# A change to a kernel

A Trainium2 kernel in raw Bass. Each change is traced through the code before it is run; then its result is given, and at the end why.

## The inputs

From the reference program:

~~~python
D_MODEL = 1024
BATCH = 1
SEQ = 512
DEPTH = 1
GROUP_HEADS = 4
HEAD_DIM = 64
GROUP_WIDTH = GROUP_HEADS * HEAD_DIM
N_GROUPS = 4
D_MIX = N_GROUPS * GROUP_WIDTH
IN_SIZES = (GROUP_WIDTH, GROUP_WIDTH, GROUP_WIDTH, GROUP_WIDTH, GROUP_HEADS, GROUP_HEADS, GROUP_WIDTH, GROUP_WIDTH, GROUP_WIDTH, GROUP_WIDTH, GROUP_WIDTH, GROUP_WIDTH, GROUP_WIDTH, GROUP_WIDTH, GROUP_WIDTH, GROUP_WIDTH)
N_IN = sum(IN_SIZES)
MLSTM_F_OFFSET = 4 * GROUP_WIDTH + GROUP_HEADS
MLSTM_CHUNK = 64
HGRN_CHUNK = 64
SCONV_WIDTH = 3
MOBA_BLOCK = 256
MOBA_TOPK = 3
MOBA_QCHUNK = 32
REL_BUCKETS = 32
REL_MAX_DIST = 128
N_MEM = 256
CROSS_HEADS = 4
CROSS_HEAD_DIM = 128
CROSS_WIDTH = CROSS_HEADS * CROSS_HEAD_DIM
D_FF = 2816
FFN_CONV_WIDTH = 3
RMS_EPS = 1e-6
NEG_BIG = -1e30
DEPTH_2 = 2
A_Q_HEADS = 8
A_KV_HEADS = 2
A_GROUP = A_Q_HEADS // A_KV_HEADS
A_WINDOW = 128
A_BLOCK = 128
B_HEADS = 8
GRID_W = 64
NA_KH = 8
NA_KW = 16
RET_HEADS = 8
RET_DK = D_MODEL // RET_HEADS
RET_CHUNK = 128
def setup_inputs(seed=0):
    out = dict(first_inputs(seed))
    for name, value in second_inputs(seed + 1).items():
        if name != "x":
            out[name + "_2"] = value
    return out
def setup_inputs(seed=0):
    import zlib
    import numpy as np
    out = dict(_drawn_inputs(seed))
    spreads = {}
    factors = {'mlstm_norm': 3.037,
     'hgrn_norm': 2.92,
     'ffn_conv_b': 8.0,
     'attn_norm_e_2': 8.0,
     'q_norm_a_2': 8.0,
     'k_norm_a_2': 8.0,
     'sink_a_2': 6.083,
     'q_norm_b_2': 8.0,
     'k_norm_b_2': 8.0,
     'rpb_b_2': 8.0,
     'ret_norm_o_2': 4.645,
     'ret_gn_o_2': 8.0,
     'mlp_norm_2': 3.254}
    for name, (base, spread) in spreads.items():
        noise = np.random.default_rng([zlib.crc32(name.encode()), seed]).standard_normal(out[name].shape)
        drawn = base * np.exp(spread * noise) if base else spread * noise
        out[name] = jnp.asarray(drawn.astype(out[name].dtype))
    for name, factor in factors.items():
        out[name] = (out[name] * factor).astype(out[name].dtype)
    return out
~~~

## The kernel

This version passes the check below. Parts that the changes do not touch are left out, as marked.

~~~python
from contextlib import ExitStack
import numpy as np
import concourse.bass as bass
from concourse import mybir
F32 = mybir.dt.float32
F32R = mybir.dt.float32r
U32 = mybir.dt.uint32
ALU = mybir.AluOpType
ACT = mybir.ActivationFunctionType
AX_X = mybir.AxisListType.X
AX_XY = mybir.AxisListType.XY
P = 128
D = 1024
KT = D // P
N = 512
T = N // P
M = 256
HD = 64
G = 256
FF1 = 2816
NEG = -1.0e30
LEAST = -3.0e38
# ... lines 23 to 29 left out
U_EVEN_IN = 18
# ... lines 31 to 33 left out
KV_EARLY = 6
# ... lines 35 to 55 left out
FIRST = {}
_n = 0
for _name, _count in ORDER:
    FIRST[_name] = _n
    _n += _count
UNITS = _n
RING = 4
FILL_START, FILL_LEVELS, FILL_MLSTM = 3, (0, 1, 2, 3, 4, 5), 5
W_IN_P = 28
FIRST_BLOCKS = (22, 23, 24, 25, 20, 21, 26, 27)
LATER_BLOCKS = tuple(range(0, 20))
assert FILL_START + 2 * len(FILL_LEVELS) + FILL_MLSTM == len(LATER_BLOCKS)
PCOL = {}
# ... lines 69 to 75 left out
    PCOL[_name] = _c
    _c += _w
PARAMS = _c
# ... lines 79 to 123 left out
def build(nc, x_in, mem_in, w_in, par_in, con_in, moba_in, alibi_in, na_in, dist_in, out):
    with ExitStack() as ctx:
        def sb(name, shape, dt=F32):
            return ctx.enter_context(nc.sbuf_tensor(name, shape, dt))
        def sem(name):
            return ctx.enter_context(nc.semaphore(name))
        gemm_ps = ctx.enter_context(nc.psum_tensor("gemm_ps", [P, 2, N], F32))
        score_ps = ctx.enter_context(nc.psum_tensor("score_ps", [P, 2, N], F32))
        turn_ps = ctx.enter_context(nc.psum_tensor("turn_ps", [P, 2, N], F32))
        out_ps = ctx.enter_context(nc.psum_tensor("out_ps", [P, 2, N], F32))
        x = sb("x", [P, KT, N])
        xh = sb("xh", [P, KT, N], F32R)
        xl = sb("xl", [P, KT, N], F32R)
# ... lines 137 to 141 left out
        y_all = sb("y_all", [P, (KT + 1) * N])
        y = y_all[:, :].rearrange("p (b n) -> p b n", n=N)
        y_r = nc.alloc_sbuf_tensor_at("y_r", [P, KT * N], F32R, offset=y_at)
        par = sb("par", [P, PARAMS])
        con = sb("con", [P, CONSTS])
        eps = sb("eps", [P, 4])
        small = sb("small", [P, 64])
        sq = sb("sq", [P, 2, N])
        rstd = sb("rstd", [P, N])
        tmp = sb("tmp", [P, 2, N])
# ... lines 152 to 155 left out
        def region(first, blocks, dt=F32):
# ... lines 157 to 160 left out
        ident = c_("ident", P)
        ones = c_("ones", P)
        def p_(name, i, p0=0, p1=P):
            return par[p0:p1, PCOL[name] + i:PCOL[name] + i + 1]
        proj1 = region(0, W_IN_P)
        M_Q, M_K, M_V, M_O, C_B, C_C, C_H, A_Q, A_K, A_V, H_Q, H_F, H_I, H_G = range(0, W_IN_P, 2)
        edge = region(28, 4)
        conv_padded = arena[:, 24 * N:25 * N + 4]
        values1 = arena[:, 32 * N:34 * N].rearrange("p (t c) -> p t c", c=G)
# ... lines 170 to 173 left out
        moba_bias = region(8, 4)
# ... lines 175 to 179 left out
        E_AQ, E_AK, E_AV, E_BQ, E_BK, E_BV = 0, 4, 5, 6, 10, 14
        proj2 = region(0, U_EVEN_IN)
        values_a = arena[:, 18 * N:19 * N].rearrange("p (t c) -> p t c", c=P)
        values_b = arena[:, 19 * N:23 * N].rearrange("p (t c) -> p t c", c=4 * P)
        alibi = arena[:, 23 * N:29 * N].rearrange("p (h k) -> p h k", h=8)
        na_all = arena[:, 29 * N:43 * N]
        na_bias = [na_all[:, 0:8 * 256].rearrange("p (h k) -> p h k", h=8),
                   na_all[:, 8 * 256:8 * 640].rearrange("p (h k) -> p h k", h=8),
                   na_all[:, 8 * 640:8 * 896].rearrange("p (h k) -> p h k", h=8)]
        na_bias = [na_bias[0], na_bias[1], na_bias[1], na_bias[2]]
# ... lines 190 to 200 left out
        def memory_unit(u):
            return FIRST["memory0"] + u if u < KV_EARLY else FIRST["memory1"] + u - KV_EARLY
        def later_unit(i):
            return FIRST["in"] + 1 + len(FIRST_BLOCKS) + i
# ... lines 205 to 259 stand in the diff
        cross_v = arena[:, 13 * N:15 * N].rearrange("p (t c) -> p t c", c=N)
        mem_raw = arena[:, 20 * N:24 * N].rearrange("p (b m) -> p b m", m=M)
        mem_h = arena_r[:, 36 * N:40 * N].rearrange("p (b m) -> p b m", m=M)
        mem_l = arena_r[:, 0:4 * N].rearrange("p (b m) -> p b m", m=M)
# ... lines 264 to 283 left out
        dve_step = sem("dve_step")
# ... lines 285 to 298 left out
        values_free = sem("values_free")
        scores_ready = sem("scores_ready")
        scores_used = sem("scores_used")
        logits_ready = sem("logits_ready")
        exp_ready = sem("exp_ready")
        probs_ready = sem("probs_ready")
        probs_turned = sem("probs_turned")
        probs_copied = sem("probs_copied")
        keys_ready = sem("keys_ready")
        item_done = sem("item_done")
        high_ready = sem("high_ready")
        group_used = sem("group_used")
# ... lines 311 to 338 left out
            def take(s, by=1):
                taken[s] = taken.get(s, 0) + by
                eng.wait_ge(s, taken[s])
# ... lines 342 to 375 left out
        def _(pe):
            take, taken = counter(pe)
            meetings, blocks_split = [0], [0]
            def meet():
                meetings[0] += 1
                pe.drain().then_inc(at_pe, 1)
                pe.wait_ge(at_act, meetings[0])
                pe.wait_ge(at_dve, meetings[0])
# ... lines 384 to 397 left out
            def unit(n, h, l, nkt=KT, width=N):
                pe.wait_ge(unit_split, n + 1)
                if n >= 2:
                    pe.wait_ge(emptied, n - 1)
                products(n, nkt, h, l, width)
# ... lines 403 to 413 left out
            def units(n0, count, h, l, nkt=KT, width=N, fresh=False, summing=False):
                if fresh:
                    pe.wait_ge(unit_split, n0 + 1)
                    if n0 >= 2:
                        pe.wait_ge(emptied, n0 - 1)
# ... lines 419 to 463 left out
            def turn_values(blocks):
                for i, a in enumerate(blocks):
                    if i >= 2:
                        take(copied_v)
                    for t in range(a.shape[1] // P):
# ... lines 469 to 479 stand in the diff
                    take(probs_ready)
                    for c in range(it["nk"] // P):
                        m = pe.transpose(turn_ps[:, i % 2, c * P:(c + 1) * P], y[:, i % 3, c * P:(c + 1) * P],
                                         ident)
                    m.then_inc(probs_turned, 1)
                def values(i, it):
# ... lines 486 to 492 stand in the diff
                                      stop=(c == chunks - 1))
                    m.then_inc(item_done, 1)
                n = len(items)
                for i in range(n + 3):
                    if i < n:
                        scores(i, items[i])
                    if 2 <= i < n + 2:
# ... lines 500 to 509 stand in the diff
                                 values1[:, j, h * HD:(h + 1) * HD], w[:, j * N + j * P:(j + 1) * N], **flags)
            filled = [0]
            def fill(count=1):
                for _ in range(count):
                    unit(later_unit(filled[0]), xh, xl)
                    filled[0] += 1
            def mlstm():
# ... lines 517 to 525 left out
                for h in range(4):
                    w = weights[h % 2]
                    kb = (M_K if h % 2 else M_V) + h // 2
# ... lines 529 to 534 left out
                    for j in range(T + 2):
                        if j < T:
                            if h > 0 or j >= 2:
                                take(scores_used)
                            pe.matmul(score_ps[:, j % 2, j * P:N], proj1[:, kb, j * P:(j + 1) * P],
                                      proj1[:, M_Q + h // 2, j * P:N], start=True, stop=True).then_inc(scores_ready, 1)
# ... lines 541 to 551 left out
            def hgrn():
# ... lines 553 to 556 left out
                for b in range(2):
# ... lines 558 to 566 left out
                    for lev in range(len(LEVELS) + 1):
                        take(level_ready)
                        for s in range(2):
# ... lines 570 to 575 left out
                            m.then_inc(scores_ready, 1)
# ... lines 577 to 583 left out
            def retention(h, s):
                v0, v1 = (head_in[h % 2][:, b, :] for b in (2, 3))
                def scores(j):
                    for i, (kp, qp) in enumerate(((0, 0), (0, 1), (1, 0))):
                        m = pe.matmul(score_ps[:, j % 2, :], ret_qk[kp][:, 1, j * P:(j + 1) * P], ret_qk[qp][:, 0, :],
                                      start=(i == 0), stop=(i == 2))
                    m.then_inc(scores_ready, 1)
                def values(j):
                    take(weights_ready)
                    for c in range(2):
                        for i, (vp, wp) in enumerate(((0, 0), (0, 1), (1, 0))):
                            m = pe.matmul(out_ps[:, c, :], values_hl[vp][:, j, c * P:(c + 1) * P], ret_w[wp][:, j, :],
                                          start=(j == 0 and i == 0), stop=(j == T - 1 and i == 2))
                    if j == T - 1:
                        m.then_inc(weights_used, 1)
# ... lines 599 to 621 left out
                elif s == 4:
                    take(square_added)
                    pe.matmul(turn_ps[:, 0, :], ones, sq[:, 0, :], start=True, stop=True).then_inc(square_used, 1)
# ... lines 625 to 631 left out
            meet()
            for kt in range(KT):
                column_sum(kt, M, 1)
# ... lines 635 to 645 stand in the diff
            for u in range(KV_EARLY, 8):
                unit(memory_unit(u), mem_h, mem_l, width=M)
# ... lines 648 to 654 stand in the diff
                pe.wait_ge(emptied, n - 1)
                for i, o in enumerate((score_ps[:, n % 2, :], gemm_ps[:, n % 2, :])):
                    for kt in range(4):
# ... lines 658 to 660 left out
                        last = pe.matmul(o, wl[:, n % RING, w], xh[:, kt, :], start=False, stop=(kt == 3))
                last.then_inc(unit_done, 1)
# ... lines 663 to 668 left out
            units_summed(FIRST["fdown2"], *hidden[0], nkt=FF1_PARTS[2], fresh=True)
            units(FIRST["even_in"], 6, xh, xl, fresh=True, summing=True)
# ... lines 671 to 692 stand in the diff
            units(out + 2, KT - 2, xh, xl)
            added_sum()
# ... lines 695 to 730 left out
        def _(act):
            take, taken = counter(act)
            meetings, steps = [0], [0]
            def meet():
                meetings[0] += 1
                act.drain().then_inc(at_act, 1)
                act.wait_ge(at_pe, meetings[0])
                act.wait_ge(at_dve, meetings[0])
# ... lines 739 to 743 left out
            def raise_to(n):
                while raised[0] <= min(n, UNITS - 1):
                    k = raised[0]
                    act.wait_ge(unit_in[k % RING], 16 * (k // RING + 1))
                    if k >= RING:
                        act.wait_ge(unit_done, k + 1 - RING)
                    act.activation(wh[:, k % RING, :], raw[:, k % RING, :], ACT.Copy).then_inc(high_split, 1)
                    raised[0] += 1
            def squares(src, nb, width=N):
                for b in range(nb):
                    if b >= 2:
                        take(square_used)
                    act.activation(sq[:, b % 2, 0:width], src[b], ACT.Square).then_inc(square_ready, 1)
# ... lines 757 to 765 left out
            def high_and_square(src, gain, h, b, ready=None, width=N, base=None):
                if ready is not None:
                    ready(b)
                if h is not None:
                    act.activation(h[:, b, 0:width], src[:, b, 0:width], ACT.Copy,
                                   scale=p_(gain, b)).then_inc(high_made, 1)
# ... lines 772 to 776 left out
                act.activation(sq[:, b % 2, 0:width], src[:, b, 0:width],
                               ACT.Square).then_inc(square_ready if base is None else square_made, 1)
            def finish_norm(dst, width=N, bank=0):
                take(square_used, 2)
                act.activation(dst, turn_ps[:, bank, 0:width], ACT.Sqrt, bias=eps[:, 0:1],
                               scale=1.0 / D).then_inc(std_ready, 1)
            def stored(n0):
                def ready(b):
                    act.wait_ge(emptied, n0 + b + 1)
# ... lines 786 to 793 left out
            def head_norm(src):
                squares(src, len(src))
                act.activation(roots, turn_ps[:, 0, :], ACT.Sqrt, bias=eps[:, 0:1],
                               scale=1.0 / HD).then_inc(std_ready, 1)
            def copy_values(dst):
                for i, o in enumerate(dst):
                    take(turned_v)
# ... lines 801 to 820 stand in the diff
                    if whole:
                        act.activation(y[:, 5 + it["group"], :], out_ps[:, it["group"] % 2, :],
                                       ACT.Identity).then_inc(high_ready, 1)
                        return
                    o, a = xh[:, it["to"], :], out_ps[:, it["group"] % 2, :]
                    if it["turned"]:
                        o = o.rearrange("p (r c) -> p c r", r=8)
                        a = a.rearrange("p (c r) -> p c r", r=8)
# ... lines 829 to 846 stand in the diff
                act.wait_ge(emptied, n + 1)
                act.activation(proj1[:, b, :], proj1[:, b, :], ACT.Identity,
                               bias=p_("b_in", b)).then_inc(bias_added, 1)
# ... lines 850 to 854 left out
            def mlstm():
# ... lines 856 to 858 left out
                act.activation(gate_b[f, :], gate_a[f, :], ACT.Ln, bias=1.0).then_inc(gate_fun, 1)
                copy_values([values1[:, :, b * P:(b + 1) * P] for b in range(2)])
                act.drain().then_inc(values_free, 1)
                fill()
                take(cols_turned)
                act.activation(small[:, 32:48], turn_ps[:, 0, 0:16], ACT.Identity).then_inc(cols_ready, 1)
# ... lines 865 to 874 left out
                act.activation(gate_g[0:4, :], turn_ps[0:4, 1, :], ACT.Abs).then_inc(gate_fun, 1)
                for b in range(2):
                    step(act.activation(proj1[:, M_O + b, :], proj1[:, M_O + b, :], ACT.Sigmoid))
            def hgrn():
                first = [(FIRST["in"] + 1 + i, b) for i, b in enumerate(FIRST_BLOCKS)]
# ... lines 880 to 882 left out
                act.activation(small[:, 18:20], small[:, 16:18], ACT.Exp).then_inc(gate_fun, 1)
# ... lines 884 to 893 left out
                act.wait_ge(bias_added, len(first))
# ... lines 895 to 899 left out
                act.drain().then_inc(values_free, 1)
# ... lines 901 to 939 left out
            def retention(h, s):
# ... lines 941 to 951 left out
                elif s == 3:
# ... lines 953 to 956 left out
                    for c in range(2):
                        act.activation(sq[:, c, :], out_ps[:, c, :], ACT.Square).then_inc(square_made, 1)
                elif s == 4:
                    take(square_used)
                    take(square_added)
                    act.activation(rstd_r[:, :], turn_ps[:, 0, :], ACT.Sqrt, bias=eps[:, 1:2],
                                   scale=1.0 / G).then_inc(ret_std, 1)
                    if h + 1 < RH:
                        make_decay()
            def mlp(name, p):
                for b in range(FF2_PARTS[p]):
# ... lines 968 to 970 left out
                    act.activation(hidden[p % 2][0][:, b, :], sq[:, b % 2, :], ACT.Copy).then_inc(hidden_raw, 1)
# ... lines 972 to 975 left out
            def gated():
                b = 0
                for p in range(len(FF1_PARTS)):
                    for i in range(FF1_PARTS[p]):
                        take(conv_ready)
                        act.activation(sq[:, b % 2, :], tmp[:, b % 2, :], ACT.Silu,
                                       bias=p_("ffn_conv_b", b)).then_inc(hidden_raw, 1)
# ... lines 983 to 1004 left out
            finish_norm(mem_rstd, M, 1)
            head_norm([m[:, b, :] for m in (mixed, mixed_m) for b in range(2)])
            take(conv_done)
# ... lines 1008 to 1022 stand in the diff
                raise_to(FIRST["co"] + b // 2 + 3)
            prepare(y, None, None, crossed, added=True)
            prepare(x, "norm_ffn_pre", xh, lambda b: take(block_ready))
            gated()
            act.wait_ge(emptied, FIRST["fdown1"] + KT)
            act.dma_start(arena[:, 23 * N:29 * N], alibi_in).then_inc(layer_tables_in, 16)
            act.dma_start(na_all, na_in).then_inc(layer_tables_in, 16)
            prepare(y, None, None, stored(FIRST["fdown2"]), added=True)
# ... lines 1031 to 1045 stand in the diff
            for p in (1, 2, 3):
                mlp("m", p)
                raise_past(f"mdown{p - 1}")
# ... lines 1049 to 1053 left out
            act.activation(small[:, 32:48], small[:, 16:32], ACT.Ln, bias=1.0).then_inc(gate_fun, 1)
# ... lines 1055 to 1083 left out
        def _(dve):
            take, taken = counter(dve)
            meetings = [0]
            def meet():
                meetings[0] += 1
                dve.drain().then_inc(at_dve, 1)
                dve.wait_ge(at_pe, meetings[0])
                dve.wait_ge(at_act, meetings[0])
            def done(ins, s=dve_step):
                ins.then_inc(s, 1)
                take(s)
            def stt(o, a, scalar, b, op0, op1, s=dve_step):
                done(dve.scalar_tensor_tensor(out=o, in0=a, scalar=scalar, in1=b, op0=op0, op1=op1), s)
# ... lines 1097 to 1153 left out
            def store_one(n0, b, first):
                dve.wait_ge(unit_done, n0 + b + 1)
                ps = gemm_ps[:, (n0 + b) % 2, :]
# ... lines 1157 to 1160 left out
            def add(n0, gain=None, h=None, l=None):
                for b in range(KT):
                    dve.wait_ge(unit_done, n0 + b + 1)
                    done(dve.tensor_tensor(x[:, b, :], x[:, b, :], gemm_ps[:, (n0 + b) % 2, :], ALU.add), emptied)
                    if gain:
                        low(x, gain, h, l, b)
                        add_square(b)
# ... lines 1168 to 1197 stand in the diff
                        done(dve.memset(eps[:, 2:3], 0.0), group_used)
                        return
                    h, l, a = xh[:, it["to"], :], xl[:, it["to"], :], out_ps[:, it["group"] % 2, :]
                    if it["turned"]:
                        h, l = (v.rearrange("p (r c) -> p c r", r=8) for v in (h, l))
                        a = a.rearrange("p (c r) -> p c r", r=8)
                    done(dve.tensor_tensor(l, a, h.bitcast(F32), ALU.subtract), group_used)
                n = len(items)
                for i in range(n + 4):
                    if i < n:
                        logits(i, items[i])
                    if 1 <= i <= n:
                        divide(i - 1, items[i - 1])
                    if i >= 4 and items[i - 4]["last"]:
                        outputs(items[i - 4])
                    between(i)
                take(probs_turned, 3)
# ... lines 1215 to 1328 left out
                    def scores(lev):
                        mask = con[:, CCOL["level"] + lev * P:CCOL["level"] + (lev + 1) * P].bitcast(U32)
                        for s in range(2):
                            take(scores_ready)
                            done(dve.copy_predicated(
                                diagonal(s), mask.unsqueeze(1).broadcast_to([P, T, P]),
                                score_ps[:, s, :].rearrange("p (j c) -> p j c", c=P)), scores_used)
# ... lines 1336 to 1453 left out
            for b in range(KT):
                low(mem_raw, "mem_norm", mem_h, mem_l, b, dve_step, M)
            inverse(mem_rstd)
# ... lines 1457 to 1478 stand in the diff
            for b in range(KT):
                if b < 8 - KV_EARLY:
                    memory_scaled(KV_EARLY + b)
                add_normed("norm_mix_post", "norm_cross_pre", b)
            low(x, "norm_cross_pre", xh, xl, KT - 1)
            inverse()
# ... lines 1485 to 1491 stand in the diff
                dve.wait_ge(unit_done, n + 1)
                done(dve.tensor_copy(y[:, 2 * i, :], score_ps[:, n % 2, :]))
# ... lines 1494 to 1507 left out
            for b in range(6):
                scaled(FIRST["even_in"] + b, proj2[:, b, :])
# ... lines 1510 to 1533 stand in the diff
            mlp("m", 0)
            for p in (1, 2, 3):
# ... lines 1536 to 1604 left out
        heads = []
# ... lines 1606 to 1615 left out
    par = np.zeros((P, PARAMS), np.float32)
# ... lines 1617 to 1633 left out
    sink = inp["sink_a_2"][0][[0, 4, 1, 5, 2, 6, 3, 7]]
# ... lines 1635 to 1650 left out
    for t, lo, hi in ((0, 0, 2), (1, 0, 3), (3, 2, 4)):
# ... lines 1652 to 1683 left out
~~~

## The check

Each version is built for the chip and then run in the instruction-level simulator with its race detector on. The run must end, and the outputs must be finite and agree with the reference within bounds. A version can fail by a data race, a semaphore race, a deadlock, NaN or inf, wrong values, a read of memory that it has not written, or a refusal by the build. The simulator fills memory that was never written with NaN and refuses most reads of bytes that still belong to an earlier tile.

## Change 1, to the kernel above

~~~diff
--- before.py
+++ after.py
@@ -205,55 +205,38 @@
         def ret_unit(h):
             half = 0 if h in ODD_HEADS[0] else 1
             return FIRST[f"odd_in{half}"] + U_HEAD * (h - ODD_HEADS[half][0])
-        def attention_items(kind):
+        def cross_items():
+            return [dict(q=cross_q[:, b, t * P:(t + 1) * P], k=cross_k[:, b, :], nk=M,
+                         v=[cross_v[:, c, b * P:(b + 1) * P] for c in range(2)],
+                         tile=t, group=b, last=t == T - 1, first=t == 0, to=b)
+                    for b in range(4) for t in range(T)]
+        def pair_items(kind):
             items = []
-            if kind == "moba":
-                for b in range(2):
-                    for t in range(T):
-                        for s in range(2):
-                            nk = (t + 1) * P
-                            r = slice(s * HD, (s + 1) * HD)
-                            items.append(dict(
-                                q=proj1[:, A_Q + b, t * P:(t + 1) * P], k=proj1[:, (A_V if s == 0 else A_K) + b, 0:nk], nk=nk,
-                                bias=moba_bias[:, 2 * b + s, (3 - t) * P:4 * P], sink=None,
-                                v=[values1[:, c, (2 * b + s) * HD:(2 * b + s + 1) * HD] for c in range(t + 1)],
-                                rows=r, tile=t, group=b, last=t == T - 1 and s == 1, first=t == 0 and s == 0,
-                                to=4 + b, turned=False))
-            elif kind == "cross":
-                for b in range(4):
-                    for t in range(T):
-                        items.append(dict(
-                            q=cross_q[:, b, t * P:(t + 1) * P], k=cross_k[:, b, :], nk=M, bias=None,
-                            sink=None, v=[cross_v[:, c, b * P:(b + 1) * P] for c in range(2)],
-                            rows=slice(0, P), tile=t, group=b, last=t == T - 1, first=t == 0, to=b, turned=False))
-            elif kind == "window":
-                for b in range(4):
-                    for t in range(T):
-                        lo, hi = max(t - 1, 0), min(t + 2, T)
-                        for s in range(2):
-                            r = slice(s * HD, (s + 1) * HD)
-                            items.append(dict(
-                                q=proj2[:, E_AQ + b, t * P:(t + 1) * P], k=proj2[:, E_AV if s == 0 else E_AK, lo * P:hi * P],
-                                nk=(hi - lo) * P, bias=alibi[:, 2 * b + s, (lo - t + 1) * P:(hi - t + 1) * P],
-                                sink=p_("sink", 2 * b + s),
-                                v=[values_a[:, c, s * HD:(s + 1) * HD] for c in range(lo, hi)],
-                                rows=r, tile=t, group=b, last=t == T - 1 and s == 1, first=t == 0 and s == 0,
-                                to=b, turned=False))
-            else:
-                for b in range(4):
-                    for t in range(T):
-                        lo, hi = max(t - 1, 0), min(t + 2, T)
-                        for s in range(2):
-                            r = slice(s * HD, (s + 1) * HD)
-                            items.append(dict(
-                                q=proj2[:, E_BQ + b, t * P:(t + 1) * P],
-                                k=proj2[:, (E_BV if s == 0 else E_BK) + b, lo * P:hi * P],
-                                nk=(hi - lo) * P, bias=na_bias[t][:, 2 * b + s, :],
-                                sink=None,
-                                v=[values_b[:, c, (2 * b + s) * HD:(2 * b + s + 1) * HD] for c in range(lo, hi)],
-                                rows=r, tile=t, group=b, last=t == T - 1 and s == 1, first=t == 0 and s == 0,
-                                to=4 + b, turned=True))
+            for b in range(2 if kind == "moba" else 4):
+                for t in range(T):
+                    lo, hi = (0, t + 1) if kind == "moba" else (max(t - 1, 0), min(t + 2, T))
+                    qs, ks = slice(t * P, (t + 1) * P), slice(lo * P, hi * P)
+                    it = dict(nk=(hi - lo) * P, tile=t, group=b, last=t == T - 1, first=t == 0, turned=False, sink=None)
+                    heads = [slice((2 * b + s) * HD, (2 * b + s + 1) * HD) for s in range(2)]
+                    if kind == "moba":
+                        it.update(q=proj1[:, A_Q + b, qs], k=proj1[:, A_K + b, ks], to=4 + b,
+                                  bias=[moba_bias[:, 2 * b + s, (3 - t) * P:4 * P] for s in range(2)],
+                                  v=[[values1[:, c, r] for c in range(lo, hi)] for r in heads])
+                    elif kind == "window":
+                        it.update(q=proj2[:, E_AQ + b, qs], k=proj2[:, E_AK, ks], to=b,
+                                  bias=[alibi[:, 2 * b + s, (lo - t + 1) * P:(hi - t + 1) * P] for s in range(2)],
+                                  sink=par[:, PCOL["sink"] + 2 * b:PCOL["sink"] + 2 * b + 2],
+                                  v=[[values_a[:, c, s * HD:(s + 1) * HD] for c in range(lo, hi)] for s in range(2)])
+                    else:
+                        it.update(q=proj2[:, E_BQ + b, qs], k=proj2[:, E_BK + b, ks], to=4 + b, turned=True,
+                                  bias=[na_bias[t][:, 2 * b + s, :] for s in range(2)],
+                                  v=[[values_b[:, c, r] for c in range(lo, hi)] for r in heads])
+                    items.append(it)
             return items
+        def pair_probs(i, s, nk, wide):
+            a = (2 * (i % 3) + s) * (N if wide else 3 * P)
+            return y_all[:, a:a + nk]
+        pair_turned = (tmp, sq)
         cross_q = region(4, 4)
         cross_k = arena[:, 28 * N:30 * N].rearrange("p (b m) -> p b m", m=M)
         cross_vf = arena[:, 30 * N:32 * N].rearrange("p (b m) -> p b m", m=M)
@@ -469,11 +452,11 @@
                         m = pe.transpose(turn_ps[:, i % 2, t * P:(t + 1) * P], a[:, t * P:(t + 1) * P], ident)
                     m.then_inc(turned_v, 1)
                 take(copied_v, min(2, len(blocks)))
-            def attention(items, between=lambda i: None):
+            def attention(items):
                 groups0 = taken.get(group_used, 0)
                 def scores(i, it):
                     if i >= 2:
-                        take(exp_ready if it["bias"] is None else scores_used)
+                        take(exp_ready)
                     pe.matmul(score_ps[:, i % 2, 0:it["nk"]], it["q"], it["k"], start=True,
                               stop=True).then_inc(scores_ready, 1)
                 def turned(i, it):
@@ -486,7 +469,7 @@
                     take(probs_copied)
                     if it["first"] and it["group"] >= 2:
                         pe.wait_ge(group_used, groups0 + it["group"] - 1)
-                    o = out_ps[it["rows"], it["group"] % 2, it["tile"] * P:(it["tile"] + 1) * P]
+                    o = out_ps[:, it["group"] % 2, it["tile"] * P:(it["tile"] + 1) * P]
                     chunks = it["nk"] // P
                     for c in range(chunks):
                         m = pe.matmul(o, it["v"][c], y[:, 3 + i % 2, c * P:(c + 1) * P], start=(c == 0),
@@ -500,10 +483,48 @@
                         turned(i - 2, items[i - 2])
                     if i >= 3:
                         values(i - 3, items[i - 3])
+                take(exp_ready, 2)
+                taken[group_used] = groups0 + items[-1]["group"] + 1
+            def pair_attention(items, between=lambda i: None, wide=False):
+                groups0 = taken.get(group_used, 0)
+                def scores(i, it):
+                    if i:
+                        take(scores_used)
+                    for s in range(2):
+                        r = slice(s * HD, (s + 1) * HD)
+                        m = pe.matmul(score_ps[:, s, 0:it["nk"]], it["q"][r, :], it["k"][r, :], start=True, stop=True)
+                    m.then_inc(scores_ready, 1)
+                def turned(i, it):
+                    take(probs_ready)
+                    for s in range(2):
+                        a = pair_probs(i, s, it["nk"], wide)
+                        for c in range(it["nk"] // P):
+                            t = slice(c * P, (c + 1) * P)
+                            m = pe.transpose(turn_ps[:, s, t], a[:, t], ident)
+                    m.then_inc(probs_turned, 1)
+                def values(i, it):
+                    if it["first"] and it["group"] >= 2:
+                        pe.wait_ge(group_used, groups0 + it["group"] - 1)
+                    chunks = it["nk"] // P
+                    for c in range(chunks):
+                        for s in range(2):
+                            o = out_ps[s * HD:(s + 1) * HD, it["group"] % 2, it["tile"] * P:(it["tile"] + 1) * P]
+                            m = pe.matmul(o, it["v"][s][c], pair_turned[i % 2][:, s, c * P:(c + 1) * P],
+                                          start=(c == 0), stop=(c == chunks - 1))
+                    m.then_inc(item_done, 1)
+                n = len(items)
+                for i in range(n + 3):
+                    if i < n:
+                        scores(i, items[i])
+                    if i >= 3:
+                        take(probs_copied)
+                    if 2 <= i < n + 2:
+                        turned(i - 2, items[i - 2])
+                    if i >= 3:
+                        values(i - 3, items[i - 3])
                     between(i)
-                take(exp_ready if items[0]["bias"] is None else scores_used, 2)
-                if items[0]["bias"] is not None:
-                    taken[exp_ready] = taken.get(exp_ready, 0) + n
+                take(scores_used)
+                taken[exp_ready] = taken.get(exp_ready, 0) + n
                 taken[group_used] = groups0 + items[-1]["group"] + 1
             def weighted(h, w, j, **flags):
                 return pe.matmul(out_ps[(h % 2) * HD:(h % 2 + 1) * HD, h // 2, j * P:N],
@@ -635,11 +656,11 @@
             head_norm(4)
             meet()
             turn_values([proj1[:, A_V, :], proj1[:, A_V + 1, :]])
-            take(keys_ready, 2)
+            take(keys_ready)
             def early_memory(i):
-                if i % 3 == 1 and i // 3 < KV_EARLY:
-                    unit(memory_unit(i // 3), mem_h, mem_l, width=M)
-            attention(attention_items("moba"), early_memory)
+                if 1 <= i <= KV_EARLY:
+                    unit(memory_unit(i - 1), mem_h, mem_l, width=M)
+            pair_attention(pair_items("moba"), early_memory, wide=True)
             meet()
             units(FIRST["mix"], KT, xh, xl)
             added_sum()
@@ -648,7 +669,7 @@
             units(FIRST["cross_q"], 4, xh, xl, fresh=True, summing=True)
             meet()
             turn_values([cross_vf[:, b, :] for b in range(4)])
-            attention(attention_items("cross"))
+            attention(cross_items())
             meet()
             for n in range(FIRST["co"], FIRST["co"] + U_CO):
                 pe.wait_ge(unit_split, n + 1)
@@ -671,22 +692,20 @@
             pe.wait_ge(emptied, FIRST["even_in"] + 6)
             turn_values([proj2[:, E_AV, :]])
             head_norm(5)
-            take(keys_ready)
             def neighbour_unit(i):
-                if i % 3 == 1 and i // 3 < 12:
-                    unit(FIRST["even_in"] + 6 + i // 3, xh, xl)
-            attention(attention_items("window"), neighbour_unit)
+                if 1 <= i <= 12:
+                    unit(FIRST["even_in"] + 5 + i, xh, xl)
+            pair_attention(pair_items("window"), neighbour_unit)
             meet()
             turn_values([proj2[:, E_BV + b, :] for b in range(4)])
             head_norm(8)
-            take(keys_ready, 4)
             meet()
             out = FIRST["even_out"]
             def window_part(i):
-                if i in (8, 14, 20, 26):
-                    k = (i - 8) // 6
+                if i in (4, 7, 10, 13):
+                    k = (i - 4) // 3
                     begun(out + k // 2, 2 * (k % 2), 2 * (k % 2) + 2, xh, xl, fresh=False)
-            attention(attention_items("neighbour"), window_part)
+            pair_attention(pair_items("neighbour"), window_part)
             meet()
             for n in (out, out + 1):
                 products(n, KT, xh, xl, N, start=4)
@@ -801,20 +820,50 @@
                     w = o.shape[1] * P
                     act.activation(o, turn_ps[:, i % 2, 0:w].rearrange("p (t c) -> p t c", c=P),
                                    ACT.Identity).then_inc(copied_v, 1)
-            def attention(items, whole=False, between=lambda i: None):
+            def attention(items):
                 items0 = taken.get(item_done, 0)
                 def exps(i, it):
                     take(logits_ready)
                     s, a = 8 * (i % 3), y[:, i % 3, 0:it["nk"]]
-                    if it["sink"] is not None:
-                        act.activation(small[:, s + 2:s + 3], it["sink"], ACT.Exp, bias=small[:, s:s + 1], scale=-1.0)
-                    act.activation(a, score_ps[:, i % 2, 0:it["nk"]] if it["bias"] is None else a, ACT.Exp,
+                    act.activation(a, score_ps[:, i % 2, 0:it["nk"]], ACT.Exp,
                                    bias=small[:, s:s + 1], accum_out=small[:, s + 1:s + 2]).then_inc(exp_ready, 1)
                 def copies(i, it):
                     take(probs_turned)
                     if i >= 2:
                         act.wait_ge(item_done, items0 + i - 1)
                     act.activation(y[:, 3 + i % 2, 0:it["nk"]], turn_ps[:, i % 2, 0:it["nk"]],
+                                   ACT.Identity).then_inc(probs_copied, 1)
+                def outputs(i, it):
+                    act.wait_ge(item_done, items0 + i + 1)
+                    act.activation(xh[:, it["to"], :], out_ps[:, it["group"] % 2, :],
+                                   ACT.Identity).then_inc(high_ready, 1)
+                n = len(items)
+                for i in range(n + 4):
+                    if i < n:
+                        exps(i, items[i])
+                    if 2 <= i < n + 2:
+                        copies(i - 2, items[i - 2])
+                    if i >= 4 and items[i - 4]["last"]:
+                        outputs(i - 4, items[i - 4])
+                taken[item_done] = items0 + n
+            def pair_attention(items, whole=False, between=lambda i: None, wide=False):
+                items0 = taken.get(item_done, 0)
+                def exps(i, it):
+                    take(logits_ready)
+                    a = 12 * (i % 3)
+                    for s in range(2):
+                        if it["sink"] is not None:
+                            act.activation(small[:, a + 4 + s:a + 5 + s], it["sink"][:, s:s + 1], ACT.Exp,
+                                           bias=small[:, a + s:a + s + 1], scale=-1.0)
+                        p = pair_probs(i, s, it["nk"], wide)
+                        m = act.activation(p, p, ACT.Exp, bias=small[:, a + s:a + s + 1],
+                                           accum_out=small[:, a + 2 + s:a + 3 + s])
+                    m.then_inc(exp_ready, 1)
+                def copies(i, it):
+                    take(probs_turned)
+                    if i >= 2:
+                        act.wait_ge(item_done, items0 + i - 1)
+                    act.activation(pair_turned[i % 2][:, :, 0:it["nk"]], turn_ps[:, :, 0:it["nk"]],
                                    ACT.Identity).then_inc(probs_copied, 1)
                 def outputs(i, it):
                     act.wait_ge(item_done, items0 + i + 1)
@@ -829,18 +878,18 @@
                     act.activation(o, a, ACT.Identity).then_inc(high_ready, 1)
                 n = len(items)
                 for i in range(n + 4):
+                    if 2 <= i < n + 2:
+                        copies(i - 2, items[i - 2])
                     if i < n:
                         exps(i, items[i])
-                    if 2 <= i < n + 2:
-                        copies(i - 2, items[i - 2])
                     if i >= 4 and items[i - 4]["last"]:
                         outputs(i - 4, items[i - 4])
                     between(i)
                 taken[item_done] = items0 + n
             def beside(n0, count):
                 def between(i):
-                    if i % 3 == 2 and i // 3 < count:
-                        raise_to(n0 + i // 3 + 3)
+                    if 1 <= i <= count:
+                        raise_to(n0 + i + 2)
                 return between
             filled = [0]
             def add_bias(n, b):
@@ -1008,15 +1057,14 @@
             act.dma_start(arena[:, 8 * N:12 * N], moba_in).then_inc(moba_table_in, 16)
             meet()
             copy_values([values1[:, :, b * P:(b + 1) * P] for b in range(2)])
-            act.drain().then_inc(values_free, 1)
-            attention(attention_items("moba"), between=beside(FIRST["memory0"], KV_EARLY))
+            pair_attention(pair_items("moba"), between=beside(FIRST["memory0"], KV_EARLY), wide=True)
             meet()
             prepare(y, None, None, stored(FIRST["mix"]), added=True)
             prepare(x, "norm_cross_pre", xh, added_to(FIRST["memory1"] + 3, 2))
             raise_to(FIRST["co"] + 2)
             meet()
             copy_values([cross_v[:, :, b * P:(b + 1) * P] for b in range(4)])
-            attention(attention_items("cross"))
+            attention(cross_items())
             meet()
             def crossed(b):
                 act.wait_ge(emptied, FIRST["co"] + b // 2 + 1)
@@ -1031,15 +1079,14 @@
             prepare(x, "attn_norm_e_2", xh, lambda b: take(block_ready))
             raise_to(FIRST["even_in"] + 8)
             copy_values([values_a])
-            act.drain().then_inc(values_free, 1)
             take(proj_raw)
             head_norm([proj2[:, E_AQ + b, :] for b in range(5)])
-            attention(attention_items("window"), whole=True, between=beside(FIRST["even_in"] + 6, 12))
+            pair_attention(pair_items("window"), whole=True, between=beside(FIRST["even_in"] + 6, 12))
             meet()
             copy_values([values_b[:, :, b * P:(b + 1) * P] for b in range(4)])
             head_norm([proj2[:, E_BQ + b, :] for b in range(8)])
             meet()
-            attention(attention_items("neighbour"))
+            pair_attention(pair_items("neighbour"))
             meet()
             prepare(x, "mlp0", mh, stored(FIRST["even_out"]), added=True)
             mlp("m", 0)
@@ -1168,30 +1215,59 @@
             def part_heads(k, other):
                 done(dve.tensor_scalar(other, k, c_("half", 2)[:, 0:1], None, ALU.mult))
                 done(dve.tensor_scalar(k, k, c_("half", 2)[:, 1:2], None, ALU.mult), keys_ready)
-            def attention(items, between=lambda i: None, whole=False):
+            def attention(items):
                 def logits(i, it):
                     take(scores_ready)
                     s = 8 * (i % 3)
-                    ps, top = score_ps[:, i % 2, 0:it["nk"]], small[:, s:s + 1]
                     if i >= 3:
                         take(probs_turned)
-                    if it["bias"] is None:
-                        done(dve.tensor_reduce(top, ps, AX_X, ALU.max, negate=True), logits_ready)
-                        return
-                    done(dve.tensor_tensor_reduce(y[:, i % 3, 0:it["nk"]], ps, it["bias"], 1.0, LEAST, ALU.add,
-                                                  ALU.max, small[:, s + 4:s + 5]), scores_used)
-                    if it["sink"] is None:
-                        done(dve.tensor_scalar(top, small[:, s + 4:s + 5], -1.0, None, ALU.mult), logits_ready)
-                    else:
-                        stt(top, small[:, s + 4:s + 5], -1.0, it["sink"], ALU.mult, ALU.min, logits_ready)
+                    done(dve.tensor_reduce(small[:, s:s + 1], score_ps[:, i % 2, 0:it["nk"]], AX_X, ALU.max,
+                                           negate=True), logits_ready)
                 def divide(i, it):
                     take(exp_ready)
                     s = 8 * (i % 3)
                     total, a = small[:, s + 1:s + 2], y[:, i % 3, 0:it["nk"]]
-                    if it["sink"] is not None:
-                        done(dve.tensor_tensor(total, total, small[:, s + 2:s + 3], ALU.add))
                     done(dve.reciprocal(small[:, s + 3:s + 4], total))
                     done(dve.tensor_scalar(a, a, small[:, s + 3:s + 4], None, ALU.mult), probs_ready)
+                def outputs(it):
+                    take(high_ready)
+                    done(dve.tensor_tensor(xl[:, it["to"], :], out_ps[:, it["group"] % 2, :],
+                                           xh[:, it["to"], :].bitcast(F32), ALU.subtract), group_used)
+                n = len(items)
+                for i in range(n + 4):
+                    if i < n:
+                        logits(i, items[i])
+                    if 1 <= i <= n:
+                        divide(i - 1, items[i - 1])
+                    if i >= 4 and items[i - 4]["last"]:
+                        outputs(items[i - 4])
+                take(probs_turned, 3)
+            def pair_attention(items, between=lambda i: None, whole=False, wide=False):
+                def logits(i, it):
+                    take(scores_ready)
+                    if i >= 3:
+                        take(probs_turned)
+                    a = 12 * (i % 3)
+                    top, most = small[:, a:a + 2], small[:, a + 6:a + 8]
+                    for s in range(2):
+                        done(dve.tensor_tensor_reduce(pair_probs(i, s, it["nk"], wide), score_ps[:, s, 0:it["nk"]],
+                                                      it["bias"][s], 1.0, LEAST, ALU.add, ALU.max,
+                                                      small[:, a + 6 + s:a + 7 + s]), scores_used if s else dve_step)
+                    if it["sink"] is None:
+                        done(dve.tensor_scalar(top, most, -1.0, None, ALU.mult), logits_ready)
+                    else:
+                        stt(top, most, -1.0, it["sink"], ALU.mult, ALU.min, logits_ready)
+                def divide(i, it):
+                    take(exp_ready)
+                    a = 12 * (i % 3)
+                    total, part = small[:, a + 2:a + 4], small[:, a + 8:a + 10]
+                    if it["sink"] is not None:
+                        done(dve.tensor_tensor(total, total, small[:, a + 4:a + 6], ALU.add))
+                    done(dve.reciprocal(part, total))
+                    for s in range(2):
+                        p = pair_probs(i, s, it["nk"], wide)
+                        done(dve.tensor_scalar(p, p, small[:, a + 8 + s:a + 9 + s], None, ALU.mult),
+                             probs_ready if s else dve_step)
                 def outputs(it):
                     take(high_ready)
                     if whole:
@@ -1457,22 +1533,21 @@
             mixers_out()
             meet()
             dve.wait_ge(moba_table_in, 16)
-            take(values_free)
-            for b in range(2):
-                part_heads(proj1[:, A_K + b, :], proj1[:, A_V + b, :])
+            keys = proj1[:, A_K:A_K + 2, :]
+            done(dve.tensor_scalar(keys, keys, HD ** -0.5, None, ALU.mult), keys_ready)
             def memory_scaled(u):
                 o = cross_k if u < 4 else cross_vf
                 scaled(memory_unit(u), o[:, u % 4, :], width=M, rs=mem_rstd)
             def split_mixer(i):
-                if i % 3 == 2 and i // 3 < 6:
-                    b = i // 3
+                if 2 <= i <= 7:
+                    b = i - 2
                     to, src = ((0, M_O), (1, M_O + 1), (2, C_H), (3, C_H + 1), (6, H_G), (7, H_G + 1))[b]
                     split(proj1[:, src, :], xh[:, to, :], xl[:, to, :])
             def beside(i):
                 split_mixer(i)
-                if i % 3 == 1 and i // 3 < KV_EARLY:
-                    memory_scaled(i // 3)
-            attention(attention_items("moba"), beside)
+                if 1 <= i <= KV_EARLY:
+                    memory_scaled(i - 1)
+            pair_attention(pair_items("moba"), beside, wide=True)
             meet()
             store(FIRST["mix"], True, squared=True)
             inverse()
@@ -1485,7 +1560,7 @@
             for b in range(4):
                 scaled(FIRST["cross_q"] + b, cross_q[:, b, :], factor=P ** -0.5)
             meet()
-            attention(attention_items("cross"))
+            attention(cross_items())
             meet()
             for i in range(U_CO):
                 n = FIRST["co"] + i
@@ -1510,24 +1585,22 @@
             done(dve.memset(eps[:, 2:3], 0.0), proj_raw)
             sinks = par[:, PCOL["sink"]:PCOL["sink"] + 8]
             done(dve.tensor_scalar(sinks, sinks, -1.0, None, ALU.mult))
+            for name in ("ka", "kb"):
+                done(dve.tensor_scalar(p_(name, 0), p_(name, 0), HD ** -0.5, None, ALU.mult))
             head_norm([proj2[:, E_AQ + b, :] for b in range(5)], [p_("qa", 0)] * 4 + [p_("ka", 0)])
-            take(values_free)
-            part_heads(proj2[:, E_AK, :], proj2[:, E_AV, :])
             dve.wait_ge(layer_tables_in, 32)
             def neighbour_unit(i):
-                if i % 3 == 1 and i // 3 < 12:
-                    b = 6 + i // 3
+                if 1 <= i <= 12:
+                    b = 5 + i
                     scaled(FIRST["even_in"] + b, proj2[:, b, :].rearrange("p (c r) -> p r c", r=8),
                            src=lambda a: a.rearrange("p (r c) -> p r c", r=8))
-            attention(attention_items("window"), neighbour_unit, whole=True)
+            pair_attention(pair_items("window"), neighbour_unit, whole=True)
             meet()
             for b in range(4):
                 split(y[:, 5 + b, :], xh[:, b, :], xl[:, b, :])
             head_norm([proj2[:, E_BQ + b, :] for b in range(8)], [p_("qb", 0)] * 4 + [p_("kb", 0)] * 4)
-            for b in range(4):
-                part_heads(proj2[:, E_BK + b, :], proj2[:, E_BV + b, :])
-            meet()
-            attention(attention_items("neighbour"))
+            meet()
+            pair_attention(pair_items("neighbour"))
             meet()
             add(FIRST["even_out"], "mlp0", mh, ml)
             inverse()
~~~

### Trace

1. The hunks in order.
   - Item builders: `attention_items` becomes `cross_items` and `pair_items`. One pair item holds both heads of a block. `pair_probs` lies in `y_all`, and `pair_turned = (tmp, sq)`.
   - PE: `attention` is kept for cross. `pair_attention` uses both banks of `score_ps` and `turn_ps` per item, and puts two partition halves in `out_ps`.
   - PE calls: one `take(keys_ready)` in moba, none in window or neighbour; `between` indices are renumbered.
   - ACT: `pair_attention` has `small` stride 12 and does copies before exps. `beside` is renumbered and two `values_free` drains go.
   - DVE: `pair_attention` is added. Keys are scaled by `HD ** -0.5` instead of `part_heads`, and the `ka`/`kb` gains are scaled. Two `take(values_free)` go, and indices are renumbered.

2. Item counts. Moba has 2·4 = 8 items, window and neighbour 16 each. `last` is t == 3 and `first` is t == 0, once per group. Head slices (2b+s)·64 match the old `v`. The old s = 0 used the key copy from `half[:,0:1]` and s = 1 the one from `half[:,1:2]`; the new code uses rows 0–63 and 64–127 of one block. The `half` values are left out. The new factor 0.125 agrees with them if that constant carries the head scale, as nothing else printed applied one. This is the natural reading.

3. Space. Non-wide probs use stride 384, so item slot 2, s = 1 ends at 6·384 = 2304, below 5·512 = 2560 where `y[:, 5 + group]` starts for `whole`. Moba needs nk = 512: 6·512 = 3072 of 4608, and its outputs go to xh[4], xh[5]. `small` tops out at 24+10 = 34 of 64. The printed user of 32:48 is mlstm, separated by meetings. No overlap.

4. Operand legality. Scores: `it["q"][r, :]` and `it["k"][r, :]` both start at partition 0 or both at 64, so row tiles agree. Could two row tiles write one PSUM bank at once? The Trainium skill's PSUM page warns of exactly that collision. Here s = 0 writes bank 0 and s = 1 bank 1. The next item waits for `scores_used`, so no bank is shared. Values use K = 128, with output partitions 0–63 or 64–127 of one bank: different quadrants, so the interleaved `start=(c == 0)` clears only its own bits (PSUM page, zero region is bank × quadrants). The operands `values1` and `tmp`/`sq` are all F32. `tensor_tensor_reduce` takes one PSUM input and one SBUF input. The two-bank ACT read is allowed.

5. Does `turn_ps`, no longer double-buffered, get overwritten early? PE trip 3: scores(3), `take(probs_copied)` for item 0, turned(1), values(0). Trip i: copy of i-3 is taken before turned(i-2). Last trip n+2 takes item n-1, then its values. Takes are n in all. Closed by `if i >= 3: take(probs_copied)` standing before `turned`.

6. `score_ps`: PE takes `scores_used` n-1 times, then once at the end, making n. DVE raises it only on s = 1, and `done` waits for s = 0 first. Cross takes `exp_ready` n-2 plus 2. The pair version adds n to `taken[exp_ready]`. DVE takes `probs_turned` n-3 plus 3. Counters balance.

7. `pair_turned`: `copies(i)` waits `item_done` ≥ items0+i-1, so item i-2, the previous user of that buffer, is done. Probs slot i%3 is rewritten only after `take(probs_turned)` of i-3. In window, head_norm's squares used `sq`; copies(1) writes it only after `probs_turned`, which follows PE's reading matmuls in PE order. Does `scaled` or `split` use `tmp`? The bodies are left out; nothing printed says so.

8. ACT to DVE: `m.then_inc(exp_ready, 1)` sits on s = 1 only. The s = 0 exp and sink exps are earlier on ACT, which is strict FIFO by the PSUM page, and DVE also waits for the increment. The sink arithmetic: par holds -sink, `min(-max, -sink)` gives the negated top, and exp(-(-sink)+top) is exp(sink-max). Shapes are [P,2] throughout.

9. Deadlock in a middle trip i. DVE logits(i) needs scores(i), whose wait is logits(i-1). ACT copies(i-2) needs PE turned(i-2) in trip i, which needs divide(i-2) (DVE trip i-1) and copies(i-3) (ACT trip i-1). exps(i) follows logits(i). divide(i-1) needs exps(i-1). No cycle. Trip n: ACT copies(n-2) then nothing to exp; DVE divide(n-1) has exps(n-1) already.

10. Fill units. PE, trip i: unit n0+i-1; DVE empties the same in trip i; ACT raises to n0+i+2. The ring wait for k = n0+i+2 needs `unit_done` n0+i-1, meaning units through n0+i-2, done in PE trip i-1. The old spacing put ACT one trip later than DVE; now ACT is in the same trip, so high parts arrive no later relative to DVE. Window runs i = 1..12 of 19 PE trips for units 6..17; moba runs 1..6 of 11. `window_part` uses 4, 7, 10, 13, giving k = 0..3. `split_mixer` uses 2..7, giving b = 0..5. All complete.

11. `group_used`: window item 8 is the first of group 2, its values in PE trip 11 wait for one group. DVE outputs group 0 in trip 7. Closed.

12. `values_free`: one increment and one take go in moba, and one of each in window. `part_heads` no longer overwrites `A_V` or `E_AV`, so no read needs that protection. `values1` and `values_a` are awaited through `copied_v` in `turn_values`.

13. `keys_ready`: moba has one increment by `done(..., keys_ready)` and one PE take. Neighbour has a `meet()` after head_norm, so nothing is open there.

14. Window is the open place. PE does `head_norm(5)` and then scores(0) on `E_AQ` and `E_AK`, with the `take(keys_ready)` gone and no meeting. DVE writes those blocks in its own `head_norm`. Does PE wait for the last DVE product? The PE body of `head_norm` is left out. Its siblings end by taking what remains (`take(copied_v, min(2, len(blocks)))`, `take(exp_ready, 2)`), and DVE must release the PSUM broadcast that it multiplies. Folding 0.125 into `ka` before `head_norm` leaves that product as the last write to the key block. A closing take there would order it; no printed line shows it, and none shows its absence.

15. Weighing. Buffers, banks and counts close on printed lines. The riskiest new access is PE's first window score reading `proj2[:, E_AK, ...]` after DVE's normalisation, which hangs on an unprinted closing take. If it were missing, the race detector would report a data race first. The second risk is a use of `tmp` inside `scaled`. For the rest, `take(probs_copied)` before `turned` closes the single-buffered `turn_ps`. The forecast is a pass.

Verdict before the run: it passes the check (chance of passing: 75 in 100).

### Result

The version passed the check. It also gave the right result on a Trainium2 chip.

## Why change 1 passed

A near version deadlocked:

~~~text
DeadlockException: Deadlock detected!
simulate(): machine quiescent with 8 timeline(s) still parked — deadlock:
  Core 0: PE waits for DVE, DVE waits for PE.
  The program has branches, so an instruction said to be still to come may never run.
  Core 0: PE is stuck at I-1602 (RegisterMove, just after kernel.py:512): at_dve (Sem130) is 4 and must be >= 5. DVE I-13165 (Drain, just before kernel.py:1205) would add 1, but comes 2 instructions after I-13162, where DVE is stuck; 6 more instructions would add to it.
[cut]
~~~

From that version to this one (the hunks that bear on the fault; 3 others are left out):

~~~diff
--- before.py
+++ after.py
@@ -659,6 +659,6 @@
             take(keys_ready)
             def early_memory(i):
-                if i % 2 == 1 and i // 2 < KV_EARLY:
-                    unit(memory_unit(i // 2), mem_h, mem_l, width=M)
+                if 1 <= i <= KV_EARLY:
+                    unit(memory_unit(i - 1), mem_h, mem_l, width=M)
             pair_attention(pair_items("moba"), early_memory, wide=True)
             meet()
@@ -1540,12 +1540,12 @@
                 scaled(memory_unit(u), o[:, u % 4, :], width=M, rs=mem_rstd)
             def split_mixer(i):
-                if i % 2 == 0 and 1 <= i // 2 <= 6:
-                    b = i // 2 - 1
+                if 2 <= i <= 7:
+                    b = i - 2
                     to, src = ((0, M_O), (1, M_O + 1), (2, C_H), (3, C_H + 1), (6, H_G), (7, H_G + 1))[b]
                     split(proj1[:, src, :], xh[:, to, :], xl[:, to, :])
             def beside(i):
                 split_mixer(i)
-                if i % 2 == 1 and i // 2 < KV_EARLY:
-                    memory_scaled(i // 2)
+                if 1 <= i <= KV_EARLY:
+                    memory_scaled(i - 1)
             pair_attention(pair_items("moba"), beside, wide=True)
             meet()
~~~

The tightest place is the number of trips after merging both heads into one item. Moba now has 2·4 = 8 items. PE's loop `for i in range(n + 3)` has trips 0 to 10, while DVE's `for i in range(n + 4)` has trips 0 to 11. Each block of work hung on `between` must fit the loop of the engine that runs it, so work that PE produces and DVE consumes must fit both.

Here PE's `if 1 <= i <= KV_EARLY:` issues memory units 0 to 5 in trips 1 to 6, and DVE's `memory_scaled(i - 1)` consumes them in the same trips.

The near version used `if i % 2 == 1 and i // 2 < KV_EARLY:` on both engines, so the sixth unit fell in trip 11. DVE reaches that trip; PE does not. DVE then needs the result of a unit that PE never issues before the next meeting. The message fits: PE needs `at_dve` to reach 5 from 4, and the DVE drain I-13165 comes 2 instructions after I-13162, where DVE is stuck. That I-13162 belongs to `memory_scaled(5)` is likely, since the message does not name its line.

The same spacing placed the last `split_mixer` block in trip 12, which DVE never reaches. The deadlock hid that omission; its effect is not run. The deciding rule comes from the code: a producer's last scheduled trip must lie inside its own loop.

The trace in hindsight. The forecast was right. Step 10 decided it: moba units in trips 1 to 6 of 11 on PE, window units in 1 to 12 of 19, and `split_mixer` blocks in trips 2 to 7. It gave the ranges without naming PE's shorter loop as the danger.

Step 8 is false in "Shapes are [P,2] throughout": the sink and probability activations take [P,1] slices per head, such as `it["sink"][:, s:s + 1]`; only the DVE arithmetic on the negated top, the total and its reciprocal is [P,2].

Step 3 is false in "The printed user of 32:48 is mlstm": ACT also writes `small[:, 32:48]` from `small[:, 16:32]` with `ACT.Ln` after the `mlp` parts. That line comes after the `meet()` that follows the neighbour attention, so the conclusion of no overlap stands.

Step 2 rested on the unprinted `half` values, step 7 on unprinted `scaled` and `split`, and step 14 on the unprinted PE `head_norm`. The passing check shows no fault from any of them in the simulated run, and the chip run gave the right result.

To carry over. When merging items shortens a loop that carries side work, run each engine's own trip range and confirm that the last producer trip exists on the producing engine as well as on the consuming one.
